# A change to a kernel

A Trainium2 kernel in raw Bass. Each change is traced through the code before it is run; then its result is given, and at the end why.

## The inputs

From the reference program:

~~~python
D_MODEL = 1024
BATCH = 1
SEQ = 256
DEPTH = 2
MEM_LEN = 256
HEAD_DIM = 64
LRU_WIDTH = 256
LRU_BLOCKS = 4
LRU_BLOCK = LRU_WIDTH // LRU_BLOCKS
CONV_WIDTH = 4
LRU_C = 8.0
FOX_HEADS = 8
FOX_WIDTH = FOX_HEADS * HEAD_DIM
RET_HEADS = 4
RET_WIDTH = RET_HEADS * HEAD_DIM
MIX_WIDTH = LRU_WIDTH + FOX_WIDTH + RET_WIDTH
SPLIT_SIZES = (LRU_WIDTH, LRU_WIDTH, FOX_WIDTH, FOX_WIDTH, FOX_WIDTH, FOX_HEADS, RET_WIDTH, RET_WIDTH, RET_WIDTH, RET_WIDTH)
IN_WIDTH = sum(SPLIT_SIZES)
CROSS_HEADS = 4
CROSS_HEAD_DIM = D_MODEL // CROSS_HEADS
D_FF = ((8 * D_MODEL + 3 * 256 - 1) // (3 * 256)) * 256
Q_BLOCK = 128
RET_CHUNK = 128
ROPE_THETA = 10000.0
EPS = 1e-6
DEPTH_2 = 1
D_MIX = D_MODEL
N_HEADS = 8
N_KV_HEADS = 2
D_ATTN = N_HEADS * HEAD_DIM
D_KV = N_KV_HEADS * HEAD_DIM
WINDOW = 128
BLOCK = 128
D_GMLP = D_MIX - D_ATTN
CHUNK = 128
N_GMLP_GROUPS = 8
GMLP_GROUP_DIM = D_GMLP // N_GMLP_GROUPS
D_IN = D_ATTN + 2 * D_KV + 2 * D_GMLP
N_EXPERTS = 16
CAPACITY_FACTOR = 2
def setup_inputs(seed=0):
    out = dict(first_inputs(seed))
    for name, value in second_inputs(seed + 1).items():
        if name != "x":
            out[name + "_2"] = value
    return out
def setup_inputs(seed=0):
    import zlib
    import numpy as np
    out = dict(_drawn_inputs(seed))
    spreads = {}
    factors = {'b_rg': 8.0,
     'b_ig': 8.0,
     'post_ffn_g': 3.208,
     'b_ada_2': 6.329,
     'norm_pre_mix_2': 3.564,
     'norm_post_mix_2': 4.075,
     'sink_2': 64.0,
     'sgu_ln_g_2': 21.609,
     'sgu_ln_b_2': 200.0,
     'b_s_2': 5.673,
     'norm_out_attn_2': 5.071,
     'norm_out_gmlp_2': 5.338,
     'norm_post_ffn_2': 4.462}
    for name, (base, spread) in spreads.items():
        noise = np.random.default_rng([zlib.crc32(name.encode()), seed]).standard_normal(out[name].shape)
        drawn = base * np.exp(spread * noise) if base else spread * noise
        out[name] = __import__('jax').numpy.asarray(drawn.astype(out[name].dtype))
    for name, factor in factors.items():
        out[name] = (out[name] * factor).astype(out[name].dtype)
    return out
~~~

## The kernel

This version passes the check below. Parts that the changes do not touch are left out, as marked.

~~~python
from contextlib import ExitStack
import math
import numpy as np
import concourse.bass as bass
from concourse import mybir
F32 = mybir.dt.float32
I32 = mybir.dt.int32
F32R = mybir.dt.float32r
ALU = mybir.AluOpType
ACT = mybir.ActivationFunctionType
AX = mybir.AxisListType
EPS = 1e-6
# ... lines 13 to 68 left out
    def at(self, *name):
        family, n = self.value.get(name, (name[0], 1)) if self.first else self.value[name]
        return self.sem(family), n
# ... lines 72 to 108 left out
FILL = {("mix", 0): (("k", 0), ("k", 1), ("k", 2), ("k", 3)), ("post_mix", 0): (("v", 0), ("v", 1), ("v", 2), ("v", 3)),
        ("post_cross", 0): (("k", 0), ("k", 1)), ("post_ffn", 0): (("k", 2), ("k", 3)),
        ("mix", 1): (("v", 0), ("v", 1), ("v", 2)), ("post_mix", 1): (("v", 3),), ("post_cross", 1): (), ("post_ffn", 1): ()}
# ... lines 112 to 159 left out
def memory(nc, ctx):
# ... lines 161 to 163 left out
    M.PS = ctx.enter_context(nc.psum_tensor("PS", [128, 8, 512], F32))
# ... lines 165 to 193 left out
    with ExitStack() as first:
        M.S = sb("S", [128, 10240], F32, first)
        M.BD = sb("BD", [128, 4, 128], F32, first)
        M.MEM = [sb(n, [128, 8, 256], F32R, first) for n in ("MEMh", "MEMl")]
        M.HT2 = sb("HT", [128, 2, 8, 256], F32R, first)
        M.HT = [M.HT2[:, i] for i in range(2)]
# ... lines 200 to 267 left out
    M.small, at = {}, 0
# ... lines 269 to 278 left out
def tensor_program(e, C):
    up, at, same, M = C.sig.up, C.sig.at, C.sig.same, C.M
    PS, HT, MX, MEM, X, S = M.PS, M.HT, M.MX, M.MEM, M.X, M.S
# ... lines 282 to 284 left out
    def par(name, i=0, n=1):
        a = PC[name][0] + i
        return M.PT[:, a:a + n]
# ... lines 288 to 307 left out
    def unit(name, l, kind, n, off=0, halves=False):
        m = C.units.add(name, l, kind, n, off)
        i = m % 2
        e.wait_ge(*(at("low", m, "half") if halves else at("low", m)))
# ... lines 312 to 315 left out
    def proj_normed(name, l, n, to, norm):
        m, u = unit(name, l, "cols", n)
        ps = two(take(to, hold=True))
        for k in range(8):
            e.wait_ge(*at("hi", norm, k))
            for j in range(2):
                for i, w in enumerate(columns(u, k, j)):
                    mm(ps[:, j, :], w, HT[0][:, k, :], k == i == j == 0, False)
        beside.step()
        for j in range(2):
            for k in range(8):
                if j == 0:
                    e.wait_ge(*at("lo", norm, k))
                ins = mm(ps[:, j, :], columns(u, k, j)[0], HT[1][:, k, :], False, k == 7)
# ... lines 330 to 333 left out
    def proj_first(name, l, n, to, norm):
# ... lines 335 to 337 left out
        for k in range(8):
            if k % 4 == 0:
                e.wait_ge(*(at("high_rest") if k else at("high", m)))
            e.wait_ge(*at("hi", norm, k))
            for j in range(2):
                mm(ps[:, j, :], columns(u, k, j)[0], HT[0][:, k, :], k == j == 0, False)
        beside.step()
        for k in range(8):
            if k % 4 == 0:
                e.wait_ge(*(at("low", m) if k else at("low", m, "half")))
            for j in range(2):
                mm(ps[:, j, :], columns(u, k, j)[1], HT[0][:, k, :], False, False)
        for k in range(8):
            e.wait_ge(*at("lo", norm, k))
            for j in range(2):
                ins = mm(ps[:, j, :], columns(u, k, j)[0], HT[1][:, k, :], False, k == 7)
# ... lines 354 to 357 left out
    def proj_t(name, l, n, src, to, off=0, norm=None, halves=False):
        m, u = unit(name, l, "cols", n, off, halves)
        ps = two(take(to, hold=True))
        for j in range(2):
            for k in range(8):
                if norm and j == 0:
                    e.wait_ge(*at("biased_low", k))
                if halves and j == 0 and k == 4:
                    e.wait_ge(*at("low", m))
                ins = mm3(ps[:, j, :], part(u, slice(None), k, slice(128 * j, 128 * j + 128)), part(src, slice(None), k),
                          k == 0, k == 7)
            if j:
                ins.then_inc(*up("unit", m))
            beside.step()
        drop(to)
        same(("full", *to), ("unit", m))
    def halves_normed(name, l, n, to, b, norm):
        m, u = unit(name, l, "cols", n)
        ps = [given((*to, j), b + j) for j in range(2)]
        for k in range(8):
            e.wait_ge(*at("hi", norm, k))
            for j in range(2):
                for i, w in enumerate(columns(u, k, j)):
                    mm(ps[j][:, 0:256], w, HT[0][:, k, :], k == i == 0, k == 7 and i == 1)
        beside.step()
        for j in range(2):
            for k in range(8):
                if j == 0:
                    e.wait_ge(*at("lo", norm, k))
                ins = mm(ps[j][:, 256:512], columns(u, k, j)[0], HT[1][:, k, :], k == 0, k == 7)
# ... lines 388 to 391 left out
    def proj_halves(name, l, n, to, b):
        m, u = unit(name, l, "cols", n)
        for j in range(2):
            ps = given((*to, j), b + j)
            for k in range(8):
                w = columns(u, k, j)
                mm(two(ps), w[0], M.HT2[:, :, k, :], k == 0, False)
                ins = mm(ps[:, 0:256], w[1], HT[0][:, k, :], False, k == 7)
# ... lines 400 to 452 left out
        use = ("busy", *name)
# ... lines 454 to 472 left out
    def run_all(job):
        for _ in job:
            pass
    def fill(l, kind, n):
        if kind == "k":
            proj_t("w_ck", l, n, MEM, ("k", l, n))
        else:
            proj_r("w_cv", l, n, MEM, ("v", l, n))
    def norm_after(place, name, layer):
        units = FILL[place]
        if not units:
            busy(name, 10)
            run_all(pre_norm(name))
            return
        for u in units[:-1]:
            fill(layer, *u)
        nrm = pre_norm(name, int(len(units) == 1))
        beside.add(nrm)
        fill(layer, *units[-1])
        beside.finish(nrm)
    def ada_sum(i):
        n = ADA[i]
        sec, j = n // 4, n % 4
        e.wait_ge(*at("ada_acc", n))
        if sec in (3, 4) and j < 3:
            return
        ps, acc, ones = given(("ada", n), 3 - BASE[i // 12]), products(i, M), M.CST[:, C_ONES:C_ONES + 128]
        if sec in (2, 5):
            ins = mm(ps[:, 0:256], ones, acc, True, True)
        elif sec in (3, 4):
            for k in range(8):
                ins = mm(ps[:, k:k + 1], M.AK[:, k, :], ones[:, 0:1], True, True)
        else:
            for k in range(2):
                ins = mm(ps[:, k:k + 1], acc[:, 128 * k:128 * k + 128], ones[:, 0:1], True, True)
        ins.then_inc(*up("ada_sum", n))
    def mixer(l):
        def forget():
            yield
            e.wait_ge(*at("forget_split", l))
            ps = take(("fz", l))
            for k in range(8):
                ins = mm3(ps[0:8, 0:256], (M.FH[:, k, :], M.FL[:, k, :]), part(HT, slice(None), k), k == 0, k == 7)
            ins.then_inc(*up("full", "fz", l))
            for _ in range(6):
                yield
        def parameters():
            for _ in range(8):
                yield
        def recurrence():
            for _ in range(4):
                yield
            e.wait_ge(*at("bd", l))
            e.wait_ge(*at("conv", l))
            for g in range(2):
                ps = two(take(("gate", l, g)))
                for c in range(2):
                    ins = mm(ps[:, c, :], M.BD[:, 2 * g + c, :], M.XC[:, c, :], True, True)
                ins.then_inc(*up("full", "gate", l, g))
                yield
            for _ in range(6):
                yield
# ... lines 535 to 541 stand in the diff
            beside.add(parameters(), memory, lane=1)
        proj_t("w_in", l, 2, HT, ("q", l, 0))
        proj_t("w_in", l, 4, HT, ("kk", l, 0))
        proj_r("w_in", l, 6, HT, ("vv", l, 0))
        beside.finish(fg)
        def scores(c):
            pair = (2 * c, 2 * c + 1)
            if c:
                e.wait_ge(*at("sc_out", l, 2 * c - 1))
            elif l:
                e.wait_ge(*at("yfree", "ffn", l - 1, 0, 0))
                e.wait_ge(*at("yfree", "ffn", l - 1, 0, 1))
            if c % 2 == 0:
                e.wait_ge(*free("q", l, c // 2))
                e.wait_ge(*free("kk", l, c // 2))
            if c == 0:
                e.wait_ge(*at("forget", l))
                e.wait_ge(*at("one_hot"))
            parts = (0, 128, 128), (128, 384, 256)
            for t, (a, b, nk) in enumerate(parts):
                for h in pair:
                    po = 64 * (h % 2)
                    mm(PS[:, h % 2, a:b], M.QT[po:po + 64, c, 128 * t:128 * t + 128], M.KT[po:po + 64, c, 0:nk], t == 0, False)
            for h in pair:
                one = M.ONE[0:72, h:h + 1].broadcast_to([72, 128])
                for t, (a, b, nk) in enumerate(parts):
                    ins = mm(PS[:, h % 2, a:b], one, M.CN[:, 0:nk], False, t == 1)
                ins.then_inc(*up("scores", l, h))
        def turned(h):
            P = M.PP[(12 * l + h) % 3]
            ps = PS[:, 2, :]
            if h:
                e.wait_ge(*at("pt_out", l, h - 1))
            elif l:
                e.wait_ge(*at("yfree", "ffn", l - 1, 1, 0))
            e.wait_ge(*at("probs", l, h))
            for j in range(3):
                ins = e.transpose(ps[:, 128 * j:128 * j + 128], P[:, 128 * j:128 * j + 128], M.ID)
            ins.then_inc(*up("pt", l, h))
        def values(c):
            pair, ps = (2 * c, 2 * c + 1), PS[:, 3, 0:256]
            if c:
                e.wait_ge(*at("o_out", l, c - 1))
            elif l:
                e.wait_ge(*at("yfree", "ffn", l - 1, 1, 1))
            e.wait_ge(*at("pt_out", l, 2 * c + 1))
            if c % 2 == 0:
                e.wait_ge(*free("vv", l, c // 2))
            for m, (a, b, q) in enumerate(((0, 256, 0), (128, 256, 256))):
                for h in pair:
                    po = 64 * (h % 2)
                    ins = mm(ps[po:po + 64, a:b], M.V[:, m, 64 * h:64 * h + 64], M.PQ[h % 2][:, q:q + b - a], m == 0, m == 1)
            ins.then_inc(*up("pv", l, 2 * c + 1))
            same(("pv", l, 2 * c), ("pv", l, 2 * c + 1))
        def heads(i):
            if i < 8 and i % 2 == 0:
                scores(i // 2)
            if i >= 3 and i % 2:
                values(i // 2 - 1)
            if 0 <= i - 1 < 8:
                turned(i - 1)
        def ret_s(c):
# ... lines 604 to 628 left out
        proj_t("w_in", l, 3, HT, ("q", l, 1))
        heads(1)
        proj_t("w_in", l, 5, HT, ("kk", l, 1))
        heads(2)
        proj_r("w_in", l, 7, HT, ("vv", l, 1))
        heads(3)
        proj_r("w_in", l, 8, HT, ("rq", l), off=8)
        heads(4)
        proj_r("w_in", l, 9, HT, ("rk", l), off=8)
        heads(5)
        proj_r("w_in", l, 10, HT, ("rv", l), off=8)
        heads(6)
        proj_r("w_in", l, 11, HT, ("rg", l), off=8)
# ... lines 642 to 645 left out
        f0, f1, *late = FILL[("mix", l)]
# ... lines 647 to 655 left out
        y = ("mix", l)
# ... lines 657 to 679 left out
    def cross(l):
        def query(n):
            if n:
                proj_t("w_cq", l, n, HT, ("cq", l, n), halves=n == 1)
# ... lines 684 to 717 left out
        def out(n):
            e.wait_ge(*free("co", l, n))
            out_unit("w_co", l, n, y, of=("mix", l), start=n == 0, last=n == 3)
# ... lines 721 to 769 left out
    run_all(pre_norm(("mix", 0)))
    for l in range(2):
# ... lines 772 to 776 left out
        if l == 0:
            norm_after(("post_ffn", 0), ("mix", 1), 1)
    def second():
# ... lines 780 to 782 left out
        def keys_values():
            m, u = unit("w_in_2", 0, "cols", 2)
            ps = take(("kv2",))
            for k in range(8):
                mm3(ps[:, 0:256], part(u, slice(None), k, slice(0, 128)), part(HT, slice(None), k), k == 0, k == 7)
            for t in range(2):
                for k in range(8):
                    ins = mm3(ps[:, 256 + 128 * t:384 + 128 * t], part(HT, slice(None), k, slice(128 * t, 128 * t + 128)),
# ... lines 791 to 848 left out
        proj_t("w_in_2", 0, 0, HT, ("q2", 0), norm=("mix2",))
# ... lines 850 to 852 left out
        proj_t("w_in_2", 0, 1, HT, ("q2", 1))
        for j, (name, n) in enumerate((("v", 0), ("v", 1), ("u", 0))):
            proj_r("w_in_2", 0, (5, 6, 3)[j], HT, (name + "g", n))
        sgu = [take(("sgu", t), hold=True) for t in range(2)]
        proj_r("w_in_2", 0, 4, HT, ("ug", 1))
        for ps in sgu:
            mm(ps.rearrange("p (g c) -> p g c", g=8), M.ID, par("b_s", 0, 8).unsqueeze(2).broadcast_to([128, 8, 64]), True, False)
# ... lines 860 to 1013 left out
    def down(ex, i):
# ... lines 1015 to 1024 left out
        halves = range(11 * i, 11 * i + 11)
        for hf in range(2):
# ... lines 1027 to 1031 left out
            for s in halves:
# ... lines 1033 to 1096 left out
            carry(ex, 1)
            down(ex, 2)
            down_last(ex)
            scatter_last(ex)
        same(("hh_free", ex), ("chunk", C.loads - 1))
def scalar_program(e, C):
    up, at, M, K = C.sig.up, C.sig.at, C.M, C.M.small
    PS, HT, MX, MEM, X = M.PS, M.HT, M.MX, M.MEM, M.X
    beside = Beside()
    step, now, free, freed = C.sig.step, C.sig.now, C.free, C.freed
    units = C.units.all
    done = set()
    here = 0
    def par(name, i=0, n=1):
        a = PC[name][0] + i
        return M.PT[:, a:a + n]
    def high(m):
        e.wait_ge(*at(f"w{m % NW}", m))
        if m >= 2:
            e.wait_ge(*at("unit", m - 2))
        e.activation(M.WH[m % 2][:, :], M.SLOT[m % NW], ACT.Copy).then_inc(*up("high", m))
        done.add(m)
    def ahead():
        for m in range(here, min(here + 2, len(units))):
            if m not in done:
                high(m)
    def early():
        m = here + 1
        if m < len(units) and m not in done:
            high(m)
    def unit(between=None, *args):
        nonlocal here
        ahead()
        here += 1
        if between:
            between(*args)
        beside.step(2)
    def full(*use):
        e.wait_ge(*at("full", *use))
        i, _ = C.banks.uses[use]
        return PS[:, 4 + i, :]
    def squares(name, src, ready, tiles=(0, 1)):
        for t in tiles:
            for h in range(2):
                e.wait_ge(*at(*ready, t, h))
                e.activation(M.XN1[:, t, 512 * h:512 * h + 512], src[:, t, 512 * h:512 * h + 512], ACT.Square, scale=1.0 / 32,
                             accum_out=K["ss4"][:, 2 * t + h:2 * t + h + 1]).then_inc(*up("sq", name, t, h))
    def scaled(name, src=X, dst=M.XN1):
        for t in range(2):
            e.wait_ge(*at("rstd", name, t))
            e.activation(dst[:, t, 512:1024], src[:, t, 512:1024], ACT.Copy, scale=K["rs"][:, t:t + 1]).then_inc(
                *up("scaled_second", name, t))
    def turning(name, dst, first, chunks, gain):
        for k0 in range(0, chunks, 2):
            ps = two(full("turn", name, k0))
            for k in (k0, k0 + 1):
                g = 1.0 if gain is None else gain[:, k:k + 1]
                e.activation(dst[0][:, first + k, :], ps[:, k - k0, :], ACT.Identity, scale=g).then_inc(*up("hi", name, k))
            yield
    def norming(name, gain, ready, src, dst, rows, pad):
        squares(name, src, ready)
        yield
        scaled(name, src, rows)
# ... lines 1160 to 1169 stand in the diff
    def layer_norming(name, gain, ready):
        squares(name, X, ready)
        yield
        scaled(name)
        yield
        normed(name, gain)
    def run_all(job):
        for _ in job:
            pass
    def post_squares(y, src=None):
        for t in range(2):
            for h in range(2):
                e.wait_ge(*at("yfull", *y, t, h))
                if t or h:
                    e.wait_ge(*at("ysq", *y, *((t, 0) if h else (0, 1))))
                i = PS[:, 2 * t + h, :] if src is None else src[:, t, 512 * h:512 * h + 512]
                e.activation(M.SQ, i, ACT.Square, scale=1.0 / 32, accum_out=K["ss4"][:, 2 * t + h:2 * t + h + 1]).then_inc(
                    *up("ysq", *y, t, h))
    def fill_out(l, kind, n):
        if kind == "k":
            e.activation(M.CK[:, 2 * n:2 * n + 2, :], two(full("k", l, n)), ACT.Copy).then_inc(*freed("k", l, n))
        else:
            e.activation(M.CV[:, :, 256 * n:256 * n + 256], two(full("v", l, n)), ACT.Copy).then_inc(*freed("v", l, n))
    def norm_after(place, nrm, layer):
        units = FILL[place]
        if len(units) == 1:
            early()
            next(nrm)
        for n, u in enumerate(units[:-1]):
            unit()
            if n == (len(units) > 2):
                next(nrm)
            fill_out(layer, *u)
        if not units:
            next(nrm)
        next(nrm)
        if units:
            unit()
        run_all(nrm)
        early()
        if units:
            fill_out(layer, *units[-1])
    def parameters():
        e.wait_ge(*at("par"))
        for l in range(2):
            e.activation(K["sp2"][:, 2 * l:2 * l + 2], par(f"lam{l}", 0, 2), ACT.Abs).then_inc(*step("act_step"))
        e.wait_ge(*now("act_step"))
        e.activation(K["sp2"], K["sp2"], ACT.Exp, scale=-1.0).then_inc(*up("sp_exp"))
        e.wait_ge(*at("sp_one"))
        e.activation(K["sp4"], K["sp3"], ACT.Ln).then_inc(*up("sp_log"))
        yield
        yield
        yield
        e.activation(K["cs"], par("c", 0, 8), ACT.Tanh, scale=0.5).then_inc(*up("c_tanh"))
        yield
        yield
        yield
        yield
        yield
    def rotary():
        e.wait_ge(*at("rest_angle"))
        e.activation(M.CSN[:, :, :].rearrange("p (s t) f -> p s t f", s=2), M.REST, ACT.Sin).then_inc(*up("rot_table"))
    def mixer(l):
# ... lines 1233 to 1286 left out
        e.activation(M.LY, two(full("ly", l)), ACT.Copy).then_inc(*freed("ly", l))
        beside.add(fg, rec)
        if l == 0:
            memory = norming(("mem",), par("mem", 0, 8), ("mem",), M.XN, MEM, M.XN, 2)
# ... lines 1291 to 1347 left out
        f0, f1, *late = FILL[("mix", l)]
# ... lines 1349 to 1368 left out
    def cross(l):
# ... lines 1370 to 1387 left out
        def values(h):
            ps = two(full("co", l, h))
            if h == 0:
                e.wait_ge(*at("y", "mix", l))
# ... lines 1392 to 1400 left out
        turned(0)
        unit()
        query(3)
        scores(2)
        turned(1)
        values(0)
        unit()
        scores(3)
        turned(2)
        values(1)
        unit()
        turned(3)
        values(2)
        unit()
        values(3)
        unit()
    def ffn(l):
        def halves(o, what, l, n, b):
            full(what, l, n, 1)
            if n:
                e.wait_ge(*at("f_prod", l, n - 1))
            b = (b + BASE[l]) % 4
            e.activation(o, PS[:, 4 + b:6 + b, 256:512], ACT.Copy).then_inc(*up("f_half", what, l, n))
        def product_high(n):
            e.wait_ge(*at("f_prod", l, n))
            if n < 4:
                e.wait_ge(*at("y", "cross", l))
            else:
                e.wait_ge(*at("down", l, n - 4))
            i = n % 4
            e.activation(MX[0][:, 2 * i:2 * i + 2, :], M.A[n % 2], ACT.Copy).then_inc(*up("f_hi", l, n))
        for n in range(11):
            A = M.A[n % 2]
            if n != 1:
                unit()
            unit()
            halves(M.FG, "g", l, n, 0)
            if n == 1:
                product_high(0)
            if n > 1:
                unit()
            else:
                early()
            if n >= 2:
                e.wait_ge(*at("hid", l, n - 2))
            for j in range(2):
                e.wait_ge(*free("g", l, n, j))
            e.activation(flat(A), flat(M.FG), ACT.Tanh, scale=0.5).then_inc(*up("f_tanh", l, n))
            halves(M.FU, "u", l, n, 2)
            if n:
                early()
                product_high(n)
            else:
                unit()
        unit()
        unit()
    e.wait_ge(*at("set"))
    e.activation(K["warm"], K["zero"], ACT.Square).then_inc(*step("act_step"))
    squares(("mix", 0), X, ("x",))
    scaled(("mix", 0))
    e.wait_ge(*at("w0", 0))
    e.activation(M.WH[0][:, 0:1024], M.SLOT[0][:, 0:1024], ACT.Copy).then_inc(*up("high", 0))
# ... lines 1463 to 1469 stand in the diff
        post_squares(("mix", l))
        norm_after(("post_mix", l), layer_norming(("cross", l), par(f"pre_cross{l}", 0, 8), ("x", "mix", l)), l)
        cross(l)
        post_squares(("cross", l))
        norm_after(("post_cross", l), layer_norming(("ffn", l), par(f"pre_ffn{l}", 0, 8), ("x", "cross", l)), 1)
        ffn(l)
        post_squares(("ffn", l))
        if l == 0:
            norm_after(("post_ffn", 0), layer_norming(("mix", 1), par("pre_mix1", 0, 8), ("x", "ffn", 0)), 1)
    def second():
        nonlocal here
        squares(("mix2",), X, ("x", "ffn", 1))
        scaled(("mix2",))
        for k0 in (0, 4):
            for k in (k0 + 2, k0 + 3):
                e.wait_ge(*at("turned_in", "mix2", k % 4))
                if k >= 4:
                    e.wait_ge(*at("biased_low", k - 4))
                e.activation(M.TEMP[k % 4], two(PS[:, k % 4, :])[:, k // 4, :], ACT.Identity, scale=K["gs"][:, k:k + 1],
                             bias=K["MT"][:, k:k + 1]).then_inc(*C.sig.step("act_step"))
            for k in range(k0, k0 + 4):
                e.wait_ge(*(now("act_step") if k % 4 > 1 else at("biased", k)))
                e.activation(HT[0][:, k, :], M.TEMP[k % 4], ACT.Copy).then_inc(*up("hi", ("mix2",), k))
        def q_out(n):
            e.activation(M.QT[:, 2 * n:2 * n + 2, :], two(full("q2", n)), ACT.Copy, scale=0.125).then_inc(*freed("q2", n))
        def scores(h):
            P = M.PP[h % 3]
            e.wait_ge(*at("nmx", "second", h))
            for t in range(2):
                o, c = P[:, 256 * t:256 * t + 256], 2 * h + t
                e.activation(o, o, ACT.Exp, bias=K["nmx"][:, c:c + 1], accum_out=K["sms"][:, c:c + 1])
            e.activation(K["esk"][:, 2 * h:2 * h + 2], K["nmx"][:, 2 * h:2 * h + 2], ACT.Exp, bias=K["snk"][:, h:h + 1]).then_inc(
                *up("exp", "second", h))
        def turned(h):
            e.wait_ge(*at("pt", "second", h))
            if h >= 2:
                e.wait_ge(*at("pv", "second", h - 2))
            e.activation(M.PQ[h % 2], PS[:, 2, :], ACT.Copy).then_inc(*up("pt_out", "second", h))
            if h == 7:
                C.sig.same(("yfree", "heads2", 1, 0), ("pt_out", "second", h))
        def step(i, between=None, *args):
            if 2 <= i < 10:
                turned(i - 2)
            if between:
                between(*args)
            if i < 8:
                scores(i)
        def gelu_views(name, n):
            c = slice(256 * n, 256 * n + 256)
            return (M.VG if name == "v" else M.UG)[:, :, c], M.G1[:, :, c], M.G2[:, :, c]
        def gelu_square(name, n):
            y, t1, _ = gelu_views(name, n)
            e.activation(y, two(full(name + "g", n)), ACT.Copy).then_inc(*freed(name + "g", n))
            e.wait_ge(*free(name + "g", n))
            if name == "u":
                e.wait_ge(*at("gelu", "v", n))
            e.activation(t1, y, ACT.Square, scale=float(np.sqrt(0.044715))).then_inc(*up("gelu_sq", name, n))
        def gelu_tanh(name, n):
            _, t1, t2 = gelu_views(name, n)
            e.wait_ge(*at("gelu_poly", name, n))
            e.activation(t2, t1, ACT.Tanh, scale=float(np.sqrt(2 / np.pi))).then_inc(*up("gelu_tanh", name, n))
        unit()
# ... lines 1532 to 1562 left out
        run_all(turning(("gm",), MX, 4, 4, par("nog2", 0, 4)))
# ... lines 1564 to 1568 left out
        run_all(turning(("at",), MX, 0, 4, par("noa2", 0, 4)))
# ... lines 1570 to 1589 left out
        return e.activation(o, i, ACT.Identity, scale=K["gs"][:, 8 + k:9 + k], bias=K["MT"][:, 16 + k:17 + k])
# ... lines 1591 to 1612 left out
def vector_program(e, C):
    up, at, M, K = C.sig.up, C.sig.at, C.M, C.M.small
    PS, HT, MX, MEM, X = M.PS, M.HT, M.MX, M.MEM, M.X
# ... lines 1616 to 1620 left out
    def par(name, i=0, n=1):
        a = PC[name][0] + i
        return M.PT[:, a:a + n]
    def step():
        return C.sig.step("dve_step")
    def own():
        e.wait_ge(*now("dve_step"))
    def ts(o, i, s1, s2, o1, o2=None):
        return e.tensor_scalar(o, i, s1, None, o1) if o2 is None else e.tensor_scalar(o, i, s1, s2, o1, o2)
    def stt(o, a, s, b, o1, o2):
        return e.scalar_tensor_tensor(out=o, in0=a, scalar=s, in1=b, op0=o1, op1=o2)
    def low(m):
        i = m % 2
        e.wait_ge(*at("high", m))
        e.tensor_tensor(M.WL[i][:, :], M.SLOT[m % NW], M.WH[i][:, :].bitcast(F32),
                        ALU.subtract).then_inc(*up("low", m))
        done.add(m)
    def low_half(m, p):
        i, c = m % 2, slice(1024 * p, 1024 * p + 1024)
        e.wait_ge(*at("high", m))
        e.tensor_tensor(M.WL[i][:, c], M.SLOT[m % NW][:, c], M.WH[i][:, c].bitcast(F32),
                        ALU.subtract).then_inc(*(up("low", m) if p else up("low", m, "half")))
        done.add(m)
    def ahead(n=2):
        for m in range(here, min(here + n, len(units))):
            if m not in done:
                low(m)
    def early():
        m = here + 1
        if m < len(units) and m not in done:
            low(m)
    def split_early():
        m = here + 1
        if m not in done:
            low_half(m, 0)
            low_half(m, 1)
    def last_unit():
        nonlocal here
        ahead(1)
        here += 1
        low_half(here, 0)
    def unit(between=None, *args):
        nonlocal here
        ahead()
        here += 1
        if between:
            between(*args)
        beside.step(2)
    def full(*use):
        e.wait_ge(*at("full", *use))
        i, _ = C.banks.uses[use]
        return PS[:, 4 + i, :]
    def mean_square(name, ready, t, out):
        e.wait_ge(*ready)
        stt(K["ms"][:, t:t + 1], K["ss4"][:, 2 * t:2 * t + 1], EPS, K["ss4"][:, 2 * t + 1:2 * t + 2], ALU.add, ALU.add).then_inc(
            *up(out, *name, t))
    def norm_head(name, src=X, dst=M.XN1, together=False, behind=None):
        if together:
            for t in range(2):
                mean_square((name,), at("sq", name, t, 1), t, "ms")
        for t in range(2):
            if not together:
                mean_square((name,), at("sq", name, t, 1), t, "ms")
            e.wait_ge(*at("rstd", name, t))
            ts(dst[:, t, 0:512], src[:, t, 0:512], K["rs"][:, t:t + 1], None, ALU.mult).then_inc(*up("scaled_first", name, t))
        if behind:
            behind()
    def normed(name, gain):
        for k in range(8):
            e.wait_ge(*at("hi", name, k))
            stt(HT[1][:, k, :], two(PS[:, k % 4, :])[:, k // 4, :], gain[:, k:k + 1], HT[0][:, k, :].bitcast(F32), ALU.mult, ALU.subtract).then_inc(
                *up("lo", name, k))
    def turning(name, dst, first, chunks, gain):
        for k0 in range(0, chunks, 2):
            ps = two(full("turn", name, k0))
            e.wait_ge(*at("hi", name, k0 + 1))
            for k in (k0, k0 + 1):
                g = 1.0 if gain is None else gain[:, k:k + 1]
                ins = stt(dst[1][:, first + k, :], ps[:, k - k0, :], g, dst[0][:, first + k, :].bitcast(F32), ALU.mult, ALU.subtract)
            ins.then_inc(*freed("turn", name, k0))
            yield
    def norming(name, gain, dst=HT, *rows, pad=0):
        norm_head(name, *rows)
        for _ in range(1 + pad):
            yield
        yield from turning(name, dst, 0, 8, gain)
    def layer_norming(name, gain, behind=None):
        norm_head(name, together=name != ("mix", 0), behind=behind)
        yield
        normed(name, gain)
    def run_all(job):
        for _ in job:
            pass
    def post_norm(y, gain, src=None, tmp=M.TMP, between=None, before_sum=None):
        for t in range(2):
            if t and between:
                between()
            for h in range(2):
                if h:
                    mean_square(y, at("ysq", *y, t, 1), t, "pms")
                else:
                    e.wait_ge(*at("ysq", *y, t, 0))
                c = slice(512 * h, 512 * h + 512)
                i = PS[:, 2 * t + h, :] if src is None else src[:, t, c]
                g = gain[:, c]
                e.tensor_tensor(tmp[:, t, c], i, g, ALU.mult).then_inc(*up("yfree", *y, t, h))
            if t and before_sum:
                before_sum()
            e.wait_ge(*at("prs", *y, t))
            for h in range(2):
                c = slice(512 * h, 512 * h + 512)
                e.wait_ge(*at("yfree", *y, t, h))
                stt(X[:, t, c], tmp[:, t, c], K["rs2"][:, t:t + 1], X[:, t, c], ALU.mult, ALU.add).then_inc(*up("x", *y, t, h))
    def modulation(i):
        acc, w = products(i, M), M.AW[i % 2]
        if ADA[i] // 4 in (3, 4):
            w = w.rearrange("p a (q k) -> p a k q", k=8)
        e.wait_ge(*at(f"aw{i % 2}", i))
        if 1 < i < 8 or i > 17:
            e.wait_ge(*at("ada_sum", ADA[i - 2]))
        if i == 0:
            e.wait_ge(*at("cs"))
        ts(acc, w[:, 0], K["cs"][:, 0:1], None, ALU.mult).then_inc(*step())
        for k in range(1, 8):
            if k % 2 == 0:
                yield
            own()
            stt(acc, w[:, k], K["cs"][:, k:k + 1], acc, ALU.mult, ALU.add).then_inc(*(up("ada_acc", ADA[i]) if k == 7 else step()))
        yield
    def ada_sum(i):
        n = ADA[i]
        if n // 4 in (3, 4) and n % 4 < 3:
            return
        e.wait_ge(*at("ada_sum", n))
        i, _ = C.banks.uses[("ada", n)]
        ps, sec, j = PS[:, 4 + i, :], n // 4, n % 4
        if sec in (2, 5):
            o = M.GA[:, sec // 3, 256 * j:256 * j + 256]
            e.wait_ge(*at("ga"))
            e.tensor_tensor(o, ps[:, 0:256], o, ALU.add).then_inc(*freed("ada", n))
            return
        if sec < 2:
            s = 8 * sec + 2 * j
            o, b, i = K["MT"][:, s:s + 2], par("b_ada", s, 2), ps[:, 0:2]
        else:
            o, b, i = K["MT"][:, 8 * sec - 8:8 * sec], par("b_ada", 8 * sec, 8), ps[:, 0:8]
        stt(o, i, 1.0 if sec in (1, 4) else 0.0, b, ALU.add, ALU.add).then_inc(*freed("ada", n))
    def norm_after(place, name, gain):
        units = FILL[place]
        nrm = layer_norming(name, gain, None if len(units) > 1 else lambda: low_half(here + len(units), 1))
        if len(units) < 2:
            if units:
                low_half(here + 1, 0)
            next(nrm)
            for _ in units:
# ... lines 1776 to 1785 left out
    def parameters():
        e.wait_ge(*at("par"))
        for l in range(2):
            ts(K["sp1"][:, 2 * l:2 * l + 2], par(f"lam{l}", 0, 2), -1.0, 0.0, ALU.mult, ALU.max)
# ... lines 1790 to 1804 left out
        for l in range(2):
            ts(K["hb"][:, 4 * l:4 * l + 2], par(f"b_rg{l}", 0, 2), 0.5, None, ALU.mult)
            ins = ts(K["hb"][:, 4 * l + 2:4 * l + 4], par(f"b_ig{l}", 0, 2), 0.5, None, ALU.mult)
# ... lines 1808 to 1810 left out
        stt(K["cs"], K["cs"], 1.0, par("c", 0, 8), ALU.add, ALU.mult).then_inc(*step())
# ... lines 1812 to 1855 left out
    def mixer(l):
# ... lines 1857 to 1891 left out
        def recurrence():
            e.wait_ge(*free("lx", l))
            for c in range(2):
                o = M.XC[:, c, :]
                w = [par(f"conv_w{l}", 2 * j + c) for j in range(4)]
                ts(o, M.LX[:, c, 3:259], w[3], par(f"conv_b{l}", c), ALU.mult, ALU.add).then_inc(*step())
# ... lines 1898 to 1948 left out
        if l == 0:
            memory = norming(("mem",), par("mem", 0, 8), MEM, M.XN, M.XN, pad=2)
# ... lines 1951 to 2053 left out
        for _ in FILL[("mix", l)][2:]:
# ... lines 2055 to 2103 left out
            unit()
    def ffn(l):
        def product_low(n):
            e.wait_ge(*at("f_hi", l, n))
            i = n % 4
            e.tensor_tensor(MX[1][:, 2 * i:2 * i + 2, :], M.A[n % 2], MX[0][:, 2 * i:2 * i + 2, :].bitcast(F32),
                            ALU.subtract).then_inc(*up("hid", l, n))
        for n in range(11):
            A = M.A[n % 2]
            if n != 1:
                job = modulation(12 * l + n + 1) if n else iter(range(3))
            def halves(o, what):
                e.wait_ge(*at("f_half", what, l, n))
                for j in range(2):
                    e.tensor_tensor(o[:, j, :], full(what, l, n, j)[:, 0:256], o[:, j, :], ALU.add).then_inc(*freed(what, l, n, j))
            if n == 1:
                ada_sum(12 * l + n)
                next(job)
                unit()
                halves(M.FG, "g")
                product_low(0)
            else:
                unit()
                next(job)
                ada_sum(12 * l + n)
                unit()
                next(job)
                halves(M.FG, "g")
                if n == 0:
                    job = modulation(12 * l + 2)
                    next(job)
                next(job)
            if n > 1:
                unit()
            if n:
                next(job)
            if n < 2:
                early()
            halves(M.FU, "u")
            e.wait_ge(*at("f_tanh", l, n))
            stt(flat(A), flat(A), 1.0, flat(M.FG), ALU.add, ALU.mult).then_inc(*step())
            own()
            for j in range(2):
                e.wait_ge(*free("u", l, n, j))
            stt(flat(A), flat(A), 0.5, flat(M.FU), ALU.mult, ALU.mult).then_inc(*up("f_prod", l, n))
            if n:
                early()
                product_low(n)
            else:
                unit()
        unit()
        ada_sum(12 * l + 11)
        if l:
            last_unit()
        else:
            unit()
    nrm = layer_norming(("mix", 0), par("pre_mix0", 0, 8))
    next(nrm)
    e.wait_ge(*at("w0", 0))
    e.tensor_copy(M.WH[0][:, 1024:2048], M.SLOT[0][:, 1024:2048]).then_inc(*up("high_rest"))
    low_half(0, 0)
    e.wait_ge(*at("high_rest"))
# ... lines 2166 to 2171 stand in the diff
    ins.then_inc(*up("one_hot"))
    for l in range(2):
        mixer(l)
        e.wait_ge(*at("gb", "mix", l))
        post_norm(("mix", l), M.GB, between=None if l else ahead)
        norm_after(("post_mix", l), ("cross", l), par(f"pre_cross{l}", 0, 8))
        cross(l)
        e.wait_ge(*at("gb", "cross", l))
        post_norm(("cross", l), M.GB, before_sum=None if l else early)
        norm_after(("post_cross", l), ("ffn", l), par(f"pre_ffn{l}", 0, 8))
        ffn(l)
        e.wait_ge(*at("gb", "ffn", l))
        post_norm(("ffn", l), M.GB, before_sum=None if l else early)
        if l == 0:
            norm_after(("post_ffn", 0), ("mix", 1), par("pre_mix1", 0, 8))
    def second():
        nonlocal here
        e.wait_ge(*free("ada", 23))
        e.tensor_tensor(K["gs"][:, 0:8], par("npm2", 0, 8), K["MT"][:, 8:16], ALU.mult)
        e.tensor_tensor(K["gs"][:, 8:16], par("npf2", 0, 8), K["MT"][:, 24:32], ALU.mult).then_inc(*up("gs"))
        norm_head(("mix2",), together=True, behind=lambda: low_half(here, 1))
        e.wait_ge(*at("gs"))
        for k0 in (0, 4):
            for k in (k0, k0 + 1):
                e.wait_ge(*at("turned_in", "mix2", k % 4))
                if k >= 4:
                    e.wait_ge(*at("biased_low", k - 4))
                ts(M.TEMP[k % 4], two(PS[:, k % 4, :])[:, k // 4, :], K["gs"][:, k:k + 1], K["MT"][:, k:k + 1], ALU.mult, ALU.add).then_inc(
                    *up("biased", k))
            for k in range(k0, k0 + 4):
                e.wait_ge(*at("hi", ("mix2",), k))
                e.tensor_tensor(HT[1][:, k, :], M.TEMP[k % 4], HT[0][:, k, :].bitcast(F32), ALU.subtract).then_inc(*up("biased_low", k))
        def scores(h):
            P, col = M.PP[h % 3], 2 * h
            e.wait_ge(*at("scores", "second", h))
            if h >= 3:
                e.wait_ge(*at("pt", "second", h - 3))
            stt(P, M.CST[:, C_DIST:C_DIST + 512], float(2.0 ** -(h + 1)), PS[:, h % 2, :], ALU.mult, ALU.add).then_inc(*up("sc_out", "second", h))
            if h >= 6:
                same(("yfree", "heads2", 0, h % 2), ("sc_out", "second", h))
            e.wait_ge(*at("sc_out", "second", h))
            e.tensor_reduce(K["mxx"][:, col:col + 2], two(P), AX.X, ALU.max).then_inc(*step())
            own()
            ts(K["nmx"][:, col:col + 2], K["mxx"][:, col:col + 2], K["snk"][:, h:h + 1], -1.0, ALU.max, ALU.mult).then_inc(*up("nmx", "second", h))
        def factors(h):
            col = 2 * h
            e.wait_ge(*at("exp", "second", h))
            e.tensor_tensor(K["esk"][:, col:col + 2], K["esk"][:, col:col + 2], K["sms"][:, col:col + 2], ALU.add).then_inc(*step())
            own()
            e.reciprocal(K["rcp"][:, col:col + 2], K["esk"][:, col:col + 2]).then_inc(*up("rcp2", h))
        def values(c):
            h = 2 * c + 1
            e.wait_ge(*at("pv", "second", h))
            e.wait_ge(*at("rcp2", h))
            o = M.AT[:, :, 128 * c:128 * c + 128].rearrange("p t (h d) -> p h t d", h=2)
            e.tensor_tensor(o, PS[:, 3, 0:256].rearrange("p (h t d) -> p h t d", h=2, t=2),
                            K["rcp"][:, 4 * c:4 * c + 4].rearrange("p (h t) -> p h t", h=2).unsqueeze(3).broadcast_to([128, 2, 2, 64]),
                            ALU.mult).then_inc(*up("o2_out", h))
            if h == 7:
                same(("yfree", "heads2", 1, 1), ("o2_out", h))
        def head_step(i):
            if i < 8:
# ... lines 2234 to 2323 left out
        low_half(here, 0)
        low_half(here, 1)
        run_all(turning(("gm",), MX, 4, 4, par("nog2", 0, 4)))
# ... lines 2327 to 2334 left out
        run_all(turning(("at",), MX, 0, 4, par("noa2", 0, 4)))
# ... lines 2336 to 2443 left out
def gpsimd_program(e, C):
    up, at, M, K, D = C.sig.up, C.sig.at, C.M, C.M.small, C.D
# ... lines 2446 to 2456 left out
    def gain(row, *to):
# ... lines 2458 to 2462 left out
    for l in range(2):
        rstd(("mix", l))
        e.wait_ge(*at("lo", ("mix", l), 7))
        e.dma_start(M.WF[:, :, :], D["w_in"][l][:, 2048:2056].rearrange("(k p) n -> p k n", p=128)).then_inc(*up("wf", l, by=16))
# ... lines 2467 to 2490 left out
        gain(D["post_mix_g"][l:l + 1, :], "mix", l)
        e.wait_ge(*at("ret_var", l))
        power(K["s84"], K["s83"], 8).then_inc(*up("ret_rstd", l))
        post_rstd(("mix", l))
        rstd(("cross", l))
        e.wait_ge(*at("x", "mix", l, 1, 1))
        gain(D["post_cross_g"][l:l + 1, :], "cross", l)
# ... lines 2498 to 2500 left out
        gain(D["post_ffn_g"][l:l + 1, :], "ffn", l)
# ... lines 2502 to 2510 left out
    gain(D["norm_post_mix_2"][0:1, :], "mix2")
# ... lines 2512 to 2533 left out
def sync_program(e, C, out):
    up, at, same, M, K, D = C.sig.up, C.sig.at, C.sig.same, C.M, C.M.small, C.D
# ... lines 2536 to 2546 left out
    def load_modulation(i):
        e.wait_ge(*(at("ada_acc", ADA[i - 2]) if i % 12 > 1 else at("y", "mix", i // 12)))
# ... lines 2549 to 2557 left out
    e.dma_start(M.PT[:, :], D["params"]).then_inc(*up("par", by=16))
# ... lines 2559 to 2575 left out
    def slots_split(lo, hi):
        for m in range(n - NW, n):
            slot = (18944, 20992, 23040, 27136)[(m - 1) % NW]
            if slot < hi and slot + 2048 > lo:
# ... lines 2580 to 2601 left out
    def buffer():
# ... lines 2603 to 2610 left out
        else:
            lo, hi = M.PLACE[i]
            slots_split(lo, hi)
            if hi > 33280:
                e.wait_ge(*at("y", "mix2"))
            elif hi > 29184:
                assert n % 2
                e.wait_ge(*at("unit", n - 2))
            elif hi > 25088:
# ... lines 2620 to 2624 left out
    for ex in range(16):
        for wname in ("w_gate_2", "w_up_2", "w_down_2")[0 if ex else 1:]:
            w = D[wname][0, ex].rearrange("(p r) d -> p (r d)", p=128)
            twin = False
            for i in range(4):
# ... lines 2630 to 2632 left out
                if c > EXTRA + 4 and i % 2 == 0 and place(c) != 0 and (ex, wname, i) != (15, "w_down_2", 2):
                    twin, p = True, BESIDE[place(c)]
                    _, sem, key = buffer()
                    _, other, behind = buffer()
                    e.dma_start(M.WB[:, BIG * p:BIG * (p + 2)], w[:, BIG * i:BIG * (i + 2)]).then_inc(*up(sem, key, by=16))
                    same((other, behind), (sem, key))
# ... lines 2639 to 2655 left out
                if (ex, wname, i) == (15, "w_down_2", 3):
                    for j, piece in enumerate(PIECES):
                        lo, hi = 512 * piece[0], 512 * piece[-1] + 512
                        e.dma_start(buf[:, lo:hi], w[:, BIG * i + lo:BIG * i + hi]).then_inc(*up(f"piece{j}", 0, by=16))
# ... lines 2660 to 2674 left out
        use = use[0] if len(use) == 1 and isinstance(use[0], tuple) else use
# ... lines 2676 to 2706 left out
_DIRECT = ["x", "mem", "post_mix_g", "w_in", "w_rg", "w_ig", "w_out", "post_cross_g", "w_cq",
# ... lines 2708 to 2744 left out
~~~

## The check

Each version is built for the chip and then run in the instruction-level simulator with its race detector on. The run must end, and the outputs must be finite and agree with the reference within bounds. A version can fail by a data race, a semaphore race, a deadlock, NaN or inf, wrong values, a read of memory that it has not written, or a refusal by the build. The simulator fills memory that was never written with NaN and refuses most reads of bytes that still belong to an earlier tile.

## Change 1, to the kernel above

~~~diff
--- before.py
+++ after.py
@@ -535,7 +535,7 @@
         (proj_normed if l else proj_first)("w_in", l, 0, ("lx", l), ("mix", l))
         fg, rec = forget(), recurrence()
         beside.add(fg)
-        proj_t("w_in", l, 1, HT, ("ly", l), halves=bool(l))
+        proj_t("w_in", l, 1, HT, ("ly", l), halves=True)
         beside.add(rec)
         memory = norming(("mem",), M.XN, 2)
         if l == 0:
@@ -1160,10 +1160,10 @@
         for _ in range(pad):
             yield
         yield from turning(name, dst, 0, 8, gain)
-    def normed(name, gain):
+    def normed(name, gain, apart=True):
         for k in range(8):
             e.wait_ge(*at("turned_in", *name, k % 4))
-            if k >= 4:
+            if k >= 4 and apart:
                 e.wait_ge(*at("lo", name, k - 4))
             e.activation(HT[0][:, k, :], two(PS[:, k % 4, :])[:, k // 4, :], ACT.Identity, scale=gain[:, k:k + 1]).then_inc(
                 *up("hi", name, k))
@@ -1463,7 +1463,7 @@
     done.add(0)
     here = 0
     e.wait_ge(*at("par"))
-    normed(("mix", 0), par("pre_mix0", 0, 8))
+    normed(("mix", 0), par("pre_mix0", 0, 8), apart=False)
     early()
     for l in range(2):
         mixer(l)
@@ -2166,6 +2166,8 @@
     low_half(0, 1)
     e.wait_ge(*at("par"))
     run_all(nrm)
+    low_half(1, 0)
+    low_half(1, 1)
     e.wait_ge(*at("id"))
     for i in range(2):
         ins = e.tensor_copy(M.ONE[64 * i:64 * i + 64, :], M.ID[0:64, 0:8])
~~~

### Trace

1. The diff, hunk by hunk.
 - Tensor program, mixer: unit 1 at l = 0 goes through `proj_t` with `halves=True`. It touches WH[1], WL[1] and the signals ("low", 1, "half") and ("low", 1).
 - Scalar `normed`: a new flag `apart`. When false, the wait on ("lo", name, k - 4) is dropped. It touches PS banks 0 to 3 and HT[0].
 - Scalar start: ("mix", 0) is called with `apart=False`.
 - Vector start: `low_half(1, 0)` and `low_half(1, 1)` follow `run_all(nrm)`. They touch SLOT[1], WH[1] and WL[1].

2. Does the half signal of unit 1 exist at l = 0? `unit` waits `at("low", m, "half")` with m = 1. `low_half(1, 0)` ends in `up("low", m, "half")`, and `low_half(1, 1)` in `up("low", m)`. The tensor side waits for the second at `if halves and j == 0 and k == 4`. A row of 2048 over 8 chunks puts k = 0..3 in columns 0 to 1023, which is p = 0, and k = 4..7 in the rest. At j = 1 both halves have been waited for. The names and the ranges match.

3. Is unit 1 split twice? `low_half` does `done.add(m)`, so the later `ahead()` with here = 0 tests m = 0 and m = 1 and finds both in `done`. One increment of each signal remains. WL[1] has no earlier unit of its parity, so no reader of it is outstanding.

4. Can the earlier split close a cycle? `low_half(1, 0)` waits `at("high", 1)`. On the scalar queue that comes from `early()` right after `normed`, with m = here + 1 = 1; `high(1)` waits only for w1, since m < 2. `normed` with the flag false waits only for `turned_in`, which needs `scaled_first`, issued in `next(nrm)` earlier on the vector queue. The vector's own `normed` waits for `hi`. Nothing there needs `one_hot` or the later split. The loads' own waits are left out; the printed lines show no cycle.

5. What did the dropped wait hold? HT[0][:, k, :] for k = 4 is a different slice from k = 0, so no data of HT is at stake. The source is `two(PS[:, k % 4, :])[:, k // 4, :]`: k = 0 is bank 0, columns 0 to 255; k = 4 is bank 0, columns 256 to 511. The vector's lo 0 reads `two(PS[:, k % 4, :])[:, k // 4, :]`, bank 0, after hi 0. With the wait, scalar hi 4 came after lo 0, so the two engines never met in bank 0.

6. Does anything else order scalar hi 4 with vector lo 0? The scalar's remaining wait at k = 4 is `at("turned_in", *name, 0)`, the same event that k = 0 already met; it comes from the tensor engine, before either read. The vector waits `at("hi", name, 0)` only, so lo 0 follows hi 0 but neither precedes nor follows hi 4. For k = 5 the pair is hi 5 and lo 1 in bank 1; for k = 7, hi 7 and lo 3 in bank 3. All four are unordered.

7. Is the overlap possible in time? Before `run_all(nrm)` the vector queue runs a copy of 1024 columns, `low_half(0, 0)`, the wait for `high_rest` and `low_half(0, 1)`. The scalar may be several chunks on when lo 0 starts. No line fixes the distance.

8. Both accesses are reads; is that harmless? The Trainium skill's PSUM page says that two different engines on one bank and quadrant at the same time collide, ScalarE reads against VectorE reads and disjoint columns included, with wrong data for the readers. Both operands span all 128 partitions, so all four quadrants coincide. Other printed lines keep reads apart: vector `turning` waits `at("hi", name, k0 + 1)` before reading chunk k0, and `post_norm` waits for `ysq` before reading the bank the scalar has squared.

9. Do later users of these banks rely on the lost order? `proj_first` waits for every `lo` of the norm before its last matmuls, so `scores` writing bank 0 later follows both readers. That is closed.

10. Weighing. The halves and the early split are consistent. The fault met first is the unordered pair of reads by two engines in banks 0 to 3 during the first norm, forecast as a PSUM bank conflict. What remains open is whether the detector counts a pair of reads; failing that, the values themselves would come out right in the simulator.

Verdict before the run: it fails with a data race (chance of passing: 27 in 100).

### Result

The version failed with a data race.

~~~text
PsumBankConflict: PSUM bank conflict (core 0): Activation READ(PS) and the earlier DVE READ(PS) both use PSUM bank 0, partitions 0-31, and nothing orders them: the earlier instruction is DVE instruction #8 and engine Activation is only synchronized with DVE instructions through #4.
Prior Instruction I-11755 : DVE TensorScalarPtr wait:S[s_hi]>=1 out=[dt.float32r@HT_set+2048:[[4096, 128], [1, 256]]] in=[dt.float32@PS_set:[[4096, 128], [1, 256]], dt.float32@PT_set:[[176, 128], [1, 1]], dt.float32@HT_set:[[4096, 128], [1, 256]]] op0=AluOpType.mult reverse0=False op1=AluOpType.subtract reverse1=False apply_transpose=False is_tensor_scalar_addr=False is_scalar_tensor_tensor=True is_tensor_tensor_scan=False negate_second_output=False  update:S[s_lo]++1
Current Instruction I-10096 : ACT Activation wait:S[s_turned_in]>=1 out=[dt.float32r@HT_set+1024:[[4096, 128], [1, 256]]] in=[dt.float32@PS_set+256:[[4096, 128], [1, 256]], 0, dt.float32@PT_set+4:[[176, 128], [1, 1]], 0] func=ActivationFunctionType.Identity  update:S[s_hi]++1
~~~

## Trying a fix

Step 6 found it: `PS_set+256` into `HT_set+1024` is hi 4, DVE #8 from `PS_set` into `HT_set+2048` is lo 0, both in bank 0; DVE is known only through #4. `apart=False` must go, restoring the wait on `lo` for all four banks.

~~~diff
--- before.py
+++ after.py
@@ -1161,8 +1161,8 @@
             yield
         yield from turning(name, dst, 0, 8, gain)
-    def normed(name, gain, apart=True):
+    def normed(name, gain):
         for k in range(8):
             e.wait_ge(*at("turned_in", *name, k % 4))
-            if k >= 4 and apart:
+            if k >= 4:
                 e.wait_ge(*at("lo", name, k - 4))
             e.activation(HT[0][:, k, :], two(PS[:, k % 4, :])[:, k // 4, :], ACT.Identity, scale=gain[:, k:k + 1]).then_inc(
@@ -1464,5 +1464,5 @@
     here = 0
     e.wait_ge(*at("par"))
-    normed(("mix", 0), par("pre_mix0", 0, 8), apart=False)
+    normed(("mix", 0), par("pre_mix0", 0, 8))
     early()
     for l in range(2):
~~~

Each of hi 4 to 7 again waits for the `lo` four chunks earlier, so the two engines' reads are ordered in banks 0 to 3. No cycle appears: lo 0 to 3 need only hi 0 to 3. The halves of unit 1 and its early split stay, with one increment per signal. The remaining risk is a left-out load or wait that conflicts with the earlier split, which looks small. Chance of passing: 90 in 100.

The patched version passed the check.

The run confirms that with the wait back on hi 4 to 7 the check passes; it was not run on a chip. The patch cures the fault. It gives up the scalar engine's running more than four chunks ahead of `lo` in the first norm and keeps the `halves=True` and the early split. "`apart=False` must go" is too strong: the vector's `e.wait_ge(*at("hi", name, k))` could wait for k + 4 where k < 4 in that norm, which by the printed lines would also order the reads.

## Why change 1 failed

The rule comes from the message and from the Trainium skill's PSUM page: ScalarE and VectorE may not access one bank and quadrant at once, reads against reads included. Before the change the unconditional `if k >= 4:` wait protected the banks. On a chip an actual overlap would raise `PSUM_COLLISION` and give readers wrong data by that page (not run).

The trace in hindsight. Step 6 decided it, with step 5 placing chunks 0 and 4 in bank 0. The result settles the doubt left open in step 10: the detector does count two reads by different engines. The words there that the values would come out right otherwise were not run. Step 4 rested partly on left-out load lines, and it said so; the patched version keeps the split of unit 1 and the `halves=True` and passes, which agrees with steps 2 to 4 in the simulator. No second fault showed.

To carry over. When a wait between two engines is dropped, check whether their operands share a PSUM bank and quadrant, even where both only read and their columns differ, and look for another wait that orders them.
